# Two conditioned layers of gated attention, gated recurrent mixing and convolutional FFN

A Trainium2 kernel in raw Bass, and a series of changes to it. Each change is traced through the code, then its result is given.

The kernel runs two layers in a `Fori` loop on every engine, with every SBUF buffer at a fixed offset, many of them sharing memory. The sync engine streams weights through rings of slots, the scalar and GpSimd engines split them into high and low parts, and the tensor engine multiplies them into eight PSUM banks. The vector engine forms the conditioning vector in 24 `ada` units per layer: each pair of units fills one half of `asum`, and `ada_sums` on the tensor engine reduces that half into `bank[6]`. The memory of `asum` is the first two thirds of `hm`, which holds squares for `sum_squares` and chunks for the norms. Semaphores that count up through both layers order all of this, so most waits in the loop add a fixed amount per layer.

## The inputs

The reference program's inputs, by name, type and shape:

~~~text
x: float32 [1, 512, 1024]
c: float32 [1, 1024]
positions: int32 [1, 512]
norm1_g: float32 [2, 1024]
norm2_g: float32 [2, 1024]
ada_w: float32 [2, 1024, 6144]
ada_b: float32 [2, 6144]
w_in: float32 [2, 1024, 3360]
cmp_pos: float32 [2, 2, 32, 64]
cmp_w1: float32 [2, 2, 2048, 64]
cmp_w2: float32 [2, 2, 64, 64]
att_norm_g: float32 [2, 512]
m_conv_w: float32 [2, 4, 1024]
m_conv_b: float32 [2, 1024]
m_gate_b: float32 [2, 8]
m_norm_g: float32 [2, 512]
w_out: float32 [2, 1024, 1024]
ffn_up: float32 [2, 1024, 5632]
ffn_conv_w: float32 [2, 3, 2816]
ffn_conv_b: float32 [2, 2816]
ffn_down: float32 [2, 2816, 1024]
final_g: float32 [1024]
~~~

## The kernel

This version passes the check below. Parts that the changes do not touch are left out, as marked.

~~~python
from contextlib import ExitStack
import numpy as np
import concourse.bass as bass
from concourse import mybir
dt = mybir.dt
F32, F32R, BF16 = dt.float32, dt.float32r, dt.bfloat16
ALU = mybir.AluOpType
ACT = mybir.ActivationFunctionType
AX = mybir.AxisListType
P = 128
D = 1024
T = 512
L = 2
KD = D // P
TT = T // P
F = 2816
KF = F // P
NH, DH, NG = 8, 64, 2
R = NH // NG
MH, MD = 4, 128
MC, FC = 4, 3
HALF = 8
CB, CS = 32, 16
NC = (T - CB) // CS + 1
NCP = NC + 1
IN_COLS = 3360
EPS = 1e-6
NEG = -1e30
TINY = 1e-30
MSCALE = float(np.float32(MD ** -0.5))
C_Q, C_KC, C_VC, C_KS, C_VS, C_KW, C_VW, C_G = 0, 512, 640, 768, 896, 1024, 1152, 1280
C_MQK, C_MV, C_IF, C_MO = 1304, 2328, 2840, 2848
NGATE = 24
PARS = [("ada_b", 48), ("norm1_g", KD), ("norm2_g", KD), ("m_conv_w", 4 * KD), ("cmp_pos", CB),
        ("ffn_conv_b", KF), ("m_conv_b", KD), ("ffn_conv_w", 3 * KF), ("att_norm_g", KD // 2),
        ("m_norm_g", KD // 2)]
AB, N1, N2, MW, CP, FB, MB, FW, MG = (sum(n for _, n in PARS[:i]) for i in range(9))
NPAR = sum(n for _, n in PARS)
U_QKV, U_MV, U_MO, U_MQK, U_OUT, U_UP, U_DOWN, UNITS = 0, 6, 8, 10, 14, 18, 40, 52
SLOT = 2048
RAW, HI = 3, 2
AUNITS = 24
ARING = 4
EARLY = 8
DOWN_K = [(0, 8), (8, 15), (15, 22)]
BODY = 6
LOOPED = KF // BODY * BODY
CREDIT = 2
PB = 5
NJ = 16
J_K, J_X = 8, 12
T_BANK = (4, 5, 7, 6)
NW = NH * TT
W_OFF = [0, 512, 896, 1152]
W_ALL = 1280
def slot_need(u):
    return u - 2 if u >= RAW else (0, -2, -1)[u]
def build(nc, x, c, positions, norm1_g, norm2_g, ada_w, ada_b, w_in, cmp_pos, cmp_w1, cmp_w2,
          att_norm_g, m_conv_w, m_conv_b, m_gate_b, m_norm_g, w_out, ffn_up, ffn_conv_w,
          ffn_conv_b, ffn_down, final_g, out):
    ctx = ExitStack()
    with ctx:
        cursor = [16512]
        def place(name, shape, dtype=F32, at=None):
            size = int(np.prod(shape[1:])) * (2 if dtype == BF16 else 4)
            if at is None:
                at = cursor[0]
                cursor[0] += (size + 31) // 32 * 32
            return nc.alloc_sbuf_tensor_at(name, shape, dtype, offset=at)
        xT = place("xT", [P, KD, T])
        h_hi = place("h_hi", [P, KD, T], F32R)
        h_lo = place("h_lo", [P, KD, T], F32R)
        raw_at = cursor[0]
        w_raw = place("w_raw", [P, RAW, SLOT])
        w_lo = place("w_lo", [P, RAW, SLOT], F32R, at=raw_at)
        w_hi = place("w_hi", [P, HI, SLOT], F32R)
        rstd = place("rstd", [P, T])
        hm_at = cursor[0]
        hm = place("hm", [P, 3, T])
        asum = place("asum", [P, 2, T], at=hm_at)
        ident = place("ident", [P, P])
        identr = place("identr", [8, P], F32R)
        identb = place("identb", [P, P], BF16)
        tri = place("tri", [P, P], BF16)
        triT = place("triT", [P, P], BF16)
        ones = place("ones", [P, P])
        eps = place("eps", [P, 1])
        par_all = place("par_all", [P, 4, P])
        par = place("par", [P, NPAR])
        cact = place("cact", [P, KD])
        mod = place("mod", [P, 48])
        am = place("am", [P, 2, KD])
        cos = place("cos", [P, TT, 2, HALF])
        sin = place("sin", [P, TT, 2, HALF])
        cmask = place("cmask", [P, TT, NCP])
        gate_b = place("gate_b", [MH, L, 2])
        ada_at = cursor[0]
        a_raw = place("a_raw", [P, 2, SLOT])
        union = cursor[0]
        hid_hi = place("hid_hi", [P, KF, T], F32R)
        hid_lo = place("hid_lo", [P, KF, T], F32R)
        end = cursor[0]
        class Region:
            def __init__(self, at, stop):
                self.at, self.stop = at, stop
            def place(self, name, shape, dtype=F32):
                size = (int(np.prod(shape[1:])) * 4 + 31) // 32 * 32
                t = place(name, shape, dtype, at=self.at)
                self.at += size
                assert self.at <= self.stop, (name, self.at - self.stop)
                return t
        mix = Region(union, end)
        tok_at = mix.at
        tok = mix.place("tok", [P, NJ, TT, P])
        qk = place("qk", [P, NJ, T], F32R, at=tok_at)
        mw = place("mw", [P, 3, T], at=tok_at)
        mws = place("mws", [P, 2, W_ALL], at=tok_at + 3 * T * 4)
        v_sw = mix.place("v_sw", [P, TT, 2, NG, DH + 1])
        v_m = mix.place("v_m", [P, TT, MH, MD + 1])
        mixt_at = mix.at
        mixt = mix.place("mixt", [P, TT, D])
        a_mix = place("a_mix", [P, 2, SLOT], at=mixt_at)
        a_slot = [a_raw[:, 0, :], a_raw[:, 1, :], a_mix[:, 0, :], a_mix[:, 1, :]]
        mqk_at = mix.at
        mqk = mix.place("mqk", [P, 2 * MH, T])
        xab = place("xab", [P, 4, 2, CS // 2 * NCP], at=mqk_at)
        w1 = place("w1", [P, 2, CB // 2, DH], at=mqk_at + 8192)
        arow = mix.place("arow", [MH, T])
        late = mix.at
        pt = mix.place("pt", [P, 2, 2, T])
        rt = place("rt", [P, 2, 14, 2 * TT, HALF], at=late)
        pT = place("pT", [P, TT, 2, P], at=late)
        gif = mix.place("gif", [P, TT, NGATE + 2 * MH])
        xtok = place("xtok", [P, TT, D], at=tok_at)
        otok = place("otok", [P, TT, D], at=mixt_at)
        prow = place("prow", [P, 4, P], at=late)
        pos_i = place("pos_i", [P, TT], dt.int32, at=late + 4096)
        ang = place("ang", [P, TT, HALF], at=late + 4096 + 64)
        angn = place("angn", [P, TT, HALF], at=late + 4096 + 64 + 128)
        posf = place("posf", [P, TT], at=late + 4096 + 64 + 256)
        invf = place("invf", [P, HALF], at=late + 4096 + 64 + 288)
        over = place("over", [P, TT, HALF], at=late + 4096 + 64 + 320)
        att = Region(ada_at, union)
        ib, fb, fe, brow = (att.place(n, [MH, T]) for n in ("ib", "fb", "fe", "brow"))
        mrow = fe
        t12 = place("t12", [P, 2, 2, TT, DH], at=ada_at)
        sqb = place("sqb", [P, TT, DH], at=ada_at + 4096)
        gat = att.place("gat", [P, TT, NGATE])
        csc = place("csc", [P, TT, NH, NCP], at=hm_at)
        nrow = place("nrow", [8, 2, T], F32R, at=hm_at)
        hidk = att.place("hidk", [DH, NG, NCP])
        hidv = att.place("hidv", [DH, NG, 4, NCP])
        kcmp = att.place("kcmp", [P, NG, NCP])
        vcmp = att.place("vcmp", [P, NG, R, DH])
        w2 = att.place("w2", [DH, 2, DH])
        cmx = att.place("cmx", [P, TT, NH])
        csum = att.place("csum", [P, TT, NH])
        nmx = att.place("nmx", [P, 2, TT, R, 2])
        coef = att.place("coef", [P, 2, TT])
        acol = att.place("acol", [P, 2, TT, MH])
        den = att.place("den", [P, 2, 2])
        ssq = att.place("ssq", [P, TT, NH + MH])
        ssq2 = att.place("ssq2", [P, TT, NH + MH])
        sqj = att.place("sqj", [P, MD])
        ffn = Region(ada_at, union)
        fy = ffn.place("fy", [P, 2, T])
        ft = ffn.place("ft", [P, 2, T])
        psum = ctx.enter_context(nc.psum_tensor("psum", [P, 8, T], F32))
        bank = [psum[:, i, :] for i in range(8)]
        def sem(name):
            return ctx.enter_context(nc.semaphore(name))
        s_w = [sem(f"s_w{i}") for i in range(RAW)]
        s_a = [sem(f"s_a{i}") for i in range(ARING)]
        s_asum, s_ag = sem("s_asum"), sem("s_ag")
        s_cw = sem("s_cw")
        s_x, s_par, s_pos, s_out = sem("s_x"), sem("s_par"), sem("s_pos"), sem("s_out")
        s_const, s_ang, s_sin = sem("s_const"), sem("s_ang"), sem("s_sin")
        s_prT, s_pall, s_cact, s_xT = sem("s_prT"), sem("s_pall"), sem("s_cact"), sem("s_xT")
        s_hi, s_lo, s_used = sem("s_hi"), sem("s_lo"), sem("s_used")
        s_aused, s_mod = sem("s_aused"), sem("s_mod")
        s_sqa, s_sql, s_ss, s_rt = sem("s_sqa"), sem("s_sql"), sem("s_ss"), sem("s_rt")
        s_hm, s_hhi, s_hlo = sem("s_hm"), sem("s_hhi"), sem("s_hlo")
        s_proj = sem("s_proj")
        s_qev, s_pev, s_mvev, s_moev = (sem(n) for n in ("s_qev", "s_pev", "s_mvev", "s_moev"))
# ... lines 185 to 206 left out
        def pair(i):
            return bank[2 * i], bank[2 * i + 1]
        C_BANK = (6, 7, 4, 5)
        def score_bank(w):
            return 4 if w < NW // 2 and w % 2 else 6
        def beside(z):
            a = NW // 2 + z + (z + 2) // 3
            return [] if z >= 12 else [a, a + 1] if z % 3 == 0 else [a]
        def unit_used(eng, l, u):
            eng.wait_ge(s_used, l * UNITS + (u + 1 + CREDIT))
        def projected(eng, l, group, t):
            if t < TT - 1:
                eng.wait_ge(s_proj, l * 5 * (TT - 1) + group * (TT - 1) + t + 1)
            else:
                unit_used(eng, l, 2 * group + 1)
        ffw = ffn_conv_w.rearrange("l w (r q) -> l (w r) q", q=P)
# ... lines 223 to 242 left out
        CROW, FROW = where["c"], where["final_g"]
# ... lines 244 to 246 left out
        def _(sp):
# ... lines 248 to 251 left out
            def load(l, u, parts):
                sp.wait_ge(s_used, l * UNITS + slot_need(u) + CREDIT)
                for dst, src in parts:
                    sp.dma_start(dst, src).then_inc(s_w[u % RAW], 16)
            def slot(u, k, n):
                return w_raw[:, u % RAW, 0:k * n].rearrange("p (k n) -> p k n", k=k)
            def load_rows(l, u, w, col, n):
                half = (u % 2) * 4
                src = w.rearrange("l (k p) n -> l p k n", p=P)
                for i in range(2):
                    yield (slot(u, 4, n)[:, 2 * i:2 * i + 2, :],
                           src[l, :, half + 2 * i:half + 2 * i + 2, col:col + n])
            def load_cols(l, u, w, col, k0, k1):
                src = w.rearrange("l (k p) n -> l p k n", p=P)
                mid = (k1 - k0) // 2
                for a, b in ((0, mid), (mid, k1 - k0)):
                    yield slot(u, k1 - k0, 256)[:, a:b, :], src[l, :, k0 + a:k0 + b, col:col + 256]
            def load_ada(l, j):
                sp.wait_ge(s_aused, l * AUNITS + max(j - ARING + 1, 0) + CREDIT)
                sp.dma_start(a_slot[j % ARING].rearrange("p (k n) -> p k n", k=KD // 2),
                             ada_w.rearrange("l (k p) n -> l p k n", p=P)
                             [l, :, j % 2 * 4:j % 2 * 4 + 4, j // 2 * T:(j // 2 + 1) * T])\
                    .then_inc(s_a[j % ARING], 16)
            def load_w_in(l, u):
# ... lines 276 to 283 left out
                elif u < U_MQK:
                    load(l, u, load_rows(l, u, w_in, C_MV if u < U_MO else C_MO, 512))
                else:
                    load(l, u, load_cols(l, u, w_in, C_MQK + (u - U_MQK) * 256, 0, KD))
            def load_up(l, u, j):
                src = ffn_up.rearrange("l (k p) n -> l p k n", p=P)
                dst = w_raw[:, u % RAW, :].rearrange("p (k n) -> p k n", k=KD)
                load(l, u, [(dst[:, :, 0:P], src[l, :, :, bass.ds(j * P, P)]),
                            (dst[:, :, P:2 * P], src[l, :, :, bass.ds(j * P + F, P)])])
            with sp.Fori(0, L) as l:
# ... lines 294 to 308 left out
                for u in range(RAW, U_OUT):
# ... lines 310 to 312 left out
                    if u == 11:
                        sp.wait_ge(s_aused, l * AUNITS + AUNITS + CREDIT)
                        sp.dma_start(w2[:], cmp_w2.rearrange("l i j d -> l j i d")[l]).then_inc(s_cw, 16)
                for u in range(U_OUT, U_UP):
# ... lines 317 to 338 left out
        def _(pool):
# ... lines 340 to 359 left out
            def low(l, u, i=0):
                pool.wait_ge(s_hi, l * UNITS + i * BODY + (u + 1))
                g.tensor_tensor(w_lo[:, u % RAW, :], w_raw[:, u % RAW, :],
                                w_hi[:, u % HI, :].bitcast(F32), ALU.subtract).then_inc(s_lo, 1)
            def low_part(l, u, n):
                pool.wait_ge(s_hi, l * UNITS + u + 1)
                g.tensor_tensor(w_lo[:, u % RAW, 0:n], w_raw[:, u % RAW, 0:n],
                                w_hi[:, u % HI, 0:n].bitcast(F32), ALU.subtract).then_inc(s_lo, 1)
            def square(first, norm, c8):
                pool.wait_ge(s_xu, first + c8 + 1)
                if c8 == 0:
                    pool.wait_ge(s_ss, norm)
                    g.tensor_tensor(hm[:, 2, :], xT[:, 0, :], xT[:, 0, :], ALU.mult)
                else:
                    g.tensor_tensor(rstd[:], xT[:, c8, :], xT[:, c8, :], ALU.mult)
                    pool.drain()
                    g.tensor_tensor(hm[:, 2, :], hm[:, 2, :], rstd[:], ALU.add)
                if c8 == KD - 3:
                    pool.drain().then_inc(s_sqa, 1)
                else:
                    pool.drain()
            for c8 in range(KD - 2):
                square(0, 0, c8)
            with pool.Fori(0, L) as l:
                low(l, 0)
                pool.wait_ge(s_ss, 2 * l + 1)
                low(l, 1)
                g.memset(v_sw[:, :, :, :, DH:DH + 1], 1.0)
                g.memset(v_m[:, :, :, MD:MD + 1], 1.0)
                pool.drain().then_inc(s_vone, 1)
                for u in range(2, 16):
                    if u in (4, 5):
                        low_part(l, u, 4 * 288)
                    else:
                        low(l, u)
                for h in range(NH):
# ... lines 396 to 418 left out
                def hidden_low(l, f, i, idx):
                    pool.wait_ge(s_fhi, l * KF + i * BODY + (f + 1))
                    g.tensor_tensor(hid_lo[:, bass.ds(idx, 1), :], ft[:, f % 2:f % 2 + 1, :],
                                    hid_hi[:, bass.ds(idx, 1), :].bitcast(F32), ALU.subtract)\
                        .then_inc(s_flo, 1)
# ... lines 424 to 427 left out
                for f in range(LOOPED, KF):
                    if f + 2 + U_UP < U_DOWN:
                        low(l, U_UP + 2 + f)
                    else:
                        d = f + 2 + U_UP - U_DOWN
                        k0, k1 = DOWN_K[d % 3]
# ... lines 434 to 443 left out
        def _(act):
# ... lines 445 to 452 left out
            def rope_tables():
                act.wait_ge(s_ang, 1)
                for i in range(2):
                    s.activation(sin[:, :, i, :], ang[:], ACT.Sin)
                act.wait_ge(s_ang, 2)
                for i in range(2):
                    last = s.activation(cos[:, :, i, :], angn[:], ACT.Sin)
                last.then_inc(s_sin, 1)
                act.wait_ge(s_const, 1)
                s.activation(identr[:], ident[0:8, :], ACT.Copy)
            def last_squares(first, norm):
                for i in range(2):
                    act.wait_ge(s_xu, first + KD - 1 + i)
                    if i == 0:
                        act.wait_ge(s_ss, norm)
                    s.activation(hm[:, i, :], xT[:, KD - 2 + i, :], ACT.Square).then_inc(s_sql, 1)
            def high(l, u, i=0, n=SLOT):
                r = u % RAW
                before = u // RAW
                per = (UNITS + RAW - 1 - r) // RAW
                act.wait_ge(s_w[r], l * (32 * per) + i * (32 * BODY // RAW) + 32 * (before + 1))
                act.wait_ge(s_used, l * UNITS + i * BODY + (u - 1 + CREDIT))
                s.activation(w_hi[:, u % HI, 0:n], w_raw[:, r, 0:n], ACT.Copy).then_inc(s_hi, 1)
            def width(u):
                if u in (4, 5):
                    return 4 * 288
                if u >= U_DOWN:
                    k0, k1 = DOWN_K[(u - U_DOWN) % 3]
                    return (k1 - k0) * 256
                return SLOT
            def norm_root(norm):
                act.wait_ge(s_ss, norm + 1)
                s.activation(rstd[:], bank[7], ACT.Sqrt, bias=eps[:, 0:1], scale=1.0 / D).then_inc(s_rt, 1)
            def norm_high(chunks, shift):
                for c8 in range(KD):
                    act.wait_ge(s_hm, chunks + c8 + 1)
                    s.activation(h_hi[:, c8, :], hm[:, c8 % 3, :], ACT.Identity,
                                 bias=mod[:, shift + c8:shift + c8 + 1]).then_inc(s_hhi, 1)
            last_squares(0, 0)
            rope_tables()
            with act.Fori(0, L) as l:
# ... lines 494 to 497 left out
                def conv_first(c8):
                    s.activation(mqk[:, c8, :], bank[c8 % 4], ACT.Identity, bias=par[:, MB + c8:MB + c8 + 1],
                                 scale=par[:, MW + 3 * KD + c8:MW + 3 * KD + c8 + 1]).then_inc(s_cv1, 1)
                def conv_silu(c8):
                    act.wait_ge(s_cv2, l * 2 * MH + c8 + 1)
                    s.activation(mqk[:, c8, :], mqk[:, c8, :], ACT.Silu).then_inc(s_cv3, 1)
                def high_of(j, scale):
                    act.wait_ge(s_tp, l * NJ + (j - J_K + 4 if j >= J_K else j + 8) + 1)
                    b = T_BANK[(j - J_K + 4 if j >= J_K else j + 8) % 4]
                    s.activation(qk[:, j, :], bank[b], ACT.Copy, scale=scale).then_inc(s_thi, 1)
                for u in range(U_OUT):
# ... lines 509 to 553 left out
                def max_rows(g):
                    act.wait_ge(s_nr, l * 2 + g + 1)
                    s.activation(nrow[:, g, :], bank[6][0:8, :], ACT.Copy).then_inc(s_nrow, 1)
# ... lines 557 to 624 left out
        def _(dve):
            v = nc.vector
            PI = 3.1415925
# ... lines 628 to 639 left out
            MAGIC = 12582912.0
# ... lines 641 to 645 left out
                v.scalar_tensor_tensor(out=ang[:], in0=angn[:], scalar=-step, in1=ang[:], op0=ALU.mult, op1=ALU.add)
            dve.drain()
            v.tensor_scalar(angn[:], ang[:], float(np.pi / 2), None, ALU.add)
            v.tensor_scalar(ang[:], ang[:], PI, -PI, ALU.min, ALU.max)
            dve.drain().then_inc(s_ang, 1)
            v.tensor_scalar(over[:], angn[:], PI, -float(2 * np.pi), ALU.is_gt, ALU.mult)
            dve.drain()
            v.tensor_tensor(angn[:], angn[:], over[:], ALU.add)
            dve.drain()
            v.tensor_scalar(angn[:], angn[:], PI, -PI, ALU.min, ALU.max)
            dve.drain().then_inc(s_ang, 1)
            dve.wait_ge(s_prT, 1)
            for i in range(4):
                last = v.tensor_copy(par_all[:, i, 0:tile_rows[i]], bank[7][:, i * P:i * P + tile_rows[i]])
            last.then_inc(s_pall, 1)
            for c8 in range(KD):
                dve.wait_ge(s_xT, c8 + 1)
                v.tensor_copy(xT[:, c8, :], bank[c8 % 6]).then_inc(s_xu, 1)
            dve.drain()
            def norm(l, n, chunks, which):
                dve.wait_ge(s_rt, n + 1)
                v.reciprocal(rstd[:], rstd[:])
                dve.drain()
                shift = (0, 24)[which]
                for c8 in range(KD + 1):
                    if c8 < KD:
                        if c8 >= 3:
                            dve.wait_ge(s_hlo, chunks + c8 - 2)
                        v.scalar_tensor_tensor(out=hm[:, c8 % 3, :], in0=xT[:, c8, :],
                                               scalar=am[:, which, c8:c8 + 1], in1=rstd[:],
                                               op0=ALU.mult, op1=ALU.mult).then_inc(s_hm, 1)
                    if c8 >= 1:
                        b = c8 - 1
                        dve.wait_ge(s_hhi, chunks + b + 1)
                        v.scalar_tensor_tensor(out=h_lo[:, b, :], in0=hm[:, b % 3, :],
                                               scalar=mod[:, shift + b:shift + b + 1],
                                               in1=h_hi[:, b, :].bitcast(F32),
                                               op0=ALU.add, op1=ALU.subtract).then_inc(s_hlo, 1)
            def x_update(l, gate):
                for q in range(4):
                    unit_used(dve, l, U_OUT + q if gate == 16 else U_DOWN + 3 * q + 2)
                    for e in range(2):
                        c8 = 2 * q + e
                        ps = (pair((q + 2) % 3) if gate == 16 else pair((q + 1) % 3))[e]
                        v.scalar_tensor_tensor(out=xT[:, c8, :], in0=ps, scalar=mod[:, gate + c8:gate + c8 + 1],
                                               in1=xT[:, c8, :], op0=ALU.mult, op1=ALU.add).then_inc(s_xu, 1)
            def ada(l, j):
                g, cols = j // 2, a_slot[j % ARING].rearrange("p (k n) -> p k n", k=KD // 2)
                if j % 2 == 0:
                    dve.drain()
                    dve.wait_ge(*((s_ag, l * (AUNITS // 2) + g - 1) if g >= 2 else (s_ss, 2 * l + 1)))
                dve.wait_ge(s_a[j % ARING], l * (16 * AUNITS // ARING) + 16 * (j // ARING + 1))
                for kk in range(KD // 2):
                    k, dst = j % 2 * (KD // 2) + kk, asum[:, g % 2, :]
                    if k == 0:
                        last = v.tensor_scalar(dst, cols[:, kk, :], cact[:, k:k + 1], None, ALU.mult)
                    else:
                        last = v.scalar_tensor_tensor(out=dst, in0=cols[:, kk, :], scalar=cact[:, k:k + 1], in1=dst,
                                                      op0=ALU.mult, op1=ALU.add)
                    if kk == KD // 2 - 1:
                        last.then_inc(s_aused, 1)
                    if k < KD - 1:
                        dve.drain()
                    else:
                        dve.drain().then_inc(s_asum, 1)
            dve.wait_ge(s_cact, 1)
            with dve.Fori(0, L) as l:
                flat = par_all[:].rearrange("p a b -> p (a b)")
                at = 0
                for name, n in PARS:
                    v.tensor_copy(par[:, at:at + n], flat[:, bass.ds(l * step_of[name] + where[name], n)])
                    at += n
                dve.drain()
                for j in range(EARLY):
                    ada(l, j)
                dve.wait_ge(s_ag, l * (AUNITS // 2) + EARLY // 2)
                v.tensor_tensor(mod[:, 0:16], bank[6][:, 0:16], par[:, AB:AB + 16], ALU.add)
                dve.drain()
                v.scalar_tensor_tensor(out=am[:, 0, :], in0=mod[:, 8:16], scalar=1.0, in1=par[:, N1:N1 + KD],
                                       op0=ALU.add, op1=ALU.mult)
                dve.drain().then_inc(s_mod, 1)
                norm(l, 2 * l, 2 * KD * l, 0)
                def doubled(j, t, src):
                    return v.tensor_copy(tok[:, j:j + NG, t, :].rearrange("p g (s d) -> p g s d", s=2),
                                         src.rearrange("p (g s d) -> p g s d", g=NG, s=1)
                                         .broadcast_to([P, NG, 2, DH]))
                for j in range(EARLY, 16):
                    ada(l, j)
                for i in range(TT, 3 * TT):
                    group, t = i // TT, i % TT
                    if i == 2 * TT:
                        for j in range(16, 20):
                            ada(l, j)
                    projected(dve, l, group, t)
                    ps = bank[i % PB]
                    if group == 1:
                        doubled(J_X, t, ps[:, 0:128])
                        doubled(J_X + 2, t, ps[:, 128:256])
                        doubled(J_K, t, ps[:, 256:384])
                        last = v.tensor_copy(v_sw[:, t, 0, :, 0:DH],
                                             ps[:, 384:512].rearrange("p (g d) -> p g d", g=NG))
                    else:
                        doubled(J_K + 2, t, ps[:, 0:128])
                        v.tensor_copy(v_sw[:, t, 1, :, 0:DH], ps[:, 128:256].rearrange("p (g d) -> p g d", g=NG))
                        last = v.tensor_copy(gif[:, t, :], ps[:, 256:288])
                    last.then_inc(s_pev, 1)
                dve.drain()
                dve.wait_ge(s_sin, 1)
                dve.wait_ge(s_qev, l * TT + TT)
                heads = tok[:, 0:14].rearrange("p j t (s d) -> p j (t s) d", d=DH)
                x1, x2 = heads[:, :, :, 0:HALF], heads[:, :, :, HALF:2 * HALF]
                cosb, sinb = (m[:].rearrange("p t s d -> p (t s) d").unsqueeze(1)
                              .broadcast_to([P, 14, 2 * TT, HALF]) for m in (cos, sin))
                v.tensor_tensor(rt[:, 0], x1, sinb, ALU.mult)
                v.tensor_tensor(rt[:, 1], x2, sinb, ALU.mult)
                dve.drain()
                v.tensor_tensor(x1, x1, cosb, ALU.mult)
                v.tensor_tensor(x2, x2, cosb, ALU.mult)
                dve.drain()
                v.tensor_tensor(x1, x1, rt[:, 1], ALU.subtract)
                v.tensor_tensor(x2, x2, rt[:, 0], ALU.add)
                dve.drain().then_inc(s_rope, 1)
                for j in range(20, AUNITS):
                    ada(l, j)
                for t in range(TT):
                    projected(dve, l, 3, t)
                    v.tensor_copy(v_m[:, t, :, 0:MD], bank[t].rearrange("p (h d) -> p h d", h=MH))\
                        .then_inc(s_mvev, 1)
                dve.wait_ge(s_ag, l * (AUNITS // 2) + AUNITS // 2)
                v.tensor_tensor(mod[:, 16:48], bank[6][:, 16:48], par[:, AB + 16:AB + 48], ALU.add)
                v.memset(hidk[:], 0.0)
                v.memset(hidv[:], 0.0)
                v.memset(vcmp[:], 0.0)
                dve.drain()
                v.scalar_tensor_tensor(out=am[:, 1, :], in0=mod[:, 32:40], scalar=1.0, in1=par[:, N2:N2 + KD],
                                       op0=ALU.add, op1=ALU.mult)
                dve.drain().then_inc(s_mod, 1)
                dve.wait_ge(s_ift, l + 1)
                v.tensor_scalar(ib[:], bank[5][0:MH, :], gate_b[:, bass.ds(l, 1), 0:1].rearrange("h a b -> h (a b)"),
                                None, ALU.add)
                v.tensor_scalar(fb[:], bank[7][0:MH, :], gate_b[:, bass.ds(l, 1), 1:2].rearrange("h a b -> h (a b)"),
                                None, ALU.add)
                dve.drain()
                v.scalar_tensor_tensor(out=fe[:], in0=fb[:], scalar=-1.0, in1=fb[:], op0=ALU.mult, op1=ALU.max)
                dve.drain().then_inc(s_ib, 1)
                for n in range(4):
                    dve.wait_ge(s_tp, l * NJ + n + 1)
                    for half in range(2):
                        p0, p1 = half * DH, (half + 1) * DH
                        src = bank[T_BANK[n]][p0:p1, :].rearrange("p (n c s) -> p n c s", s=2, c=CS // 2)
                        for ab in range(2):
                            col = CP + n // 2 * CS + ab * (CS // 2)
                            last = v.tensor_tensor(
                                xab[p0:p1, n, ab, :].rearrange("p (n c) -> p n c", c=CS // 2), src[:, :, :, half],
                                par[p0:p1, col:col + CS // 2].unsqueeze(1).broadcast_to([DH, NCP, CS // 2]),
                                ALU.add)
                    last.then_inc(s_tev, 1)
                for n in range(4):
                    dve.wait_ge(s_thi, l * (NJ - 4) + n + 1)
                    v.tensor_tensor(qk[:, J_X + n, :], bank[T_BANK[n]], qk[:, J_K + n, :].bitcast(F32),
                                    ALU.subtract).then_inc(s_tev, 1)
                for h in range(NH):
                    dve.wait_ge(s_thi, l * (NJ - 4) + 4 + h + 1)
                    low = qk[DH:P, h, :]
                    v.scalar_tensor_tensor(out=low, in0=bank[T_BANK[h % 4]][DH:P, :], scalar=DH ** -0.5,
                                           in1=low.bitcast(F32), op0=ALU.mult, op1=ALU.subtract).then_inc(s_tev, 1)
                def conv_rest(c0):
                    for k in (2, 1, 0):
                        sh = MC - 1 - k
                        for c8 in (c0, c0 + 1):
                            if k == 2:
                                dve.wait_ge(s_cv1, l * 2 * MH + c8 + 1)
                            last = v.scalar_tensor_tensor(
                                out=mqk[:, c8, sh:T], in0=bank[c8 % 4][:, 0:T - sh],
                                scalar=par[:, MW + k * KD + c8:MW + k * KD + c8 + 1], in1=mqk[:, c8, sh:T],
                                op0=ALU.mult, op1=ALU.add)
                            if k == 0:
                                last.then_inc(s_cv2, 1)
                        if k:
# ... lines 825 to 882 left out
                def maxima(w):
                    h, t = w // TT, w % TT
                    b, n = score_bank(w), (t + 1) * P
                    dve.wait_ge(s_S, l * NW + w + 1)
                    v.tensor_reduce(out=nmx[:, h // R, t, h % R, :], in_=psum[:, b:b + 2, 0:n],
                                    axis=AX.X, op=ALU.max, negate=True).then_inc(s_nm, 1)
# ... lines 889 to 905 left out
                def squares(h):
                    dve.wait_ge(s_comb, l * NH + h + 1)
                    v.tensor_reduce(out=ssq[:, :, h], in_=sqb[:], axis=AX.X, op=ALU.add).then_inc(s_asq, 1)
# ... lines 909 to 992 left out
        def _(pe):
# ... lines 994 to 1009 left out
            def ada_sums(l, g):
                pe.wait_ge(s_asum, l * (AUNITS // 2) + g + 1)
                for i in range(4):
                    last = m(bank[6][:, 4 * g + i:4 * g + i + 1], asum[:, g % 2, i * P:(i + 1) * P], ones[:, 0:1],
                             start=True, stop=True)
                last.then_inc(s_ag, 1)
            def sum_squares(n):
                pe.wait_ge(s_sqa, n + 1)
                m(bank[7], ones[:], hm[:, 2, :], start=True, stop=False)
                for i in range(2):
                    pe.wait_ge(s_sql, 2 * n + 1 + i)
                    last = m(bank[7], ones[:], hm[:, i, :], start=False, stop=(i == 1))
                last.then_inc(s_ss, 1)
            def three(ps, l_hi, l_lo, r_hi, r_lo, first, last):
                m(ps, l_hi, r_hi, start=first, stop=False)
                m(ps, l_hi, r_lo, start=False, stop=False)
                return m(ps, l_lo, r_hi, start=False, stop=last)
            def tile_free(l, group, t):
                if group < 3:
                    b = group * TT + t - PB
                    if b >= TT:
                        pe.wait_ge(s_pev, l * 2 * TT + b - TT + 1)
                    elif b >= 0:
                        pe.wait_ge(s_qev, l * TT + b + 1)
                elif group == 3:
                    last = max(i for i in range(3 * TT) if i % PB == t)
                    pe.wait_ge(s_pev, l * 2 * TT + last - TT + 1)
                else:
                    pe.wait_ge(s_mvev, l * TT + t + 1)
            def token_unit(l, u, n, between=None):
                group = u // 2
                pe.wait_ge(s_lo, l * UNITS + u + 1)
                for kk in range(4):
# ... lines 1043 to 1045 left out
                    for t in range(TT):
                        if k == 0:
                            tile_free(l, group, t)
                        tile = slice(t * P, (t + 1) * P)
                        b = (group * TT + t) % PB if group < 3 else t
                        last = three(bank[b][:, 0:n], h_hi[:, k, tile], h_lo[:, k, tile],
                                     w_hi[:, u % HI, kk * n:(kk + 1) * n], w_lo[:, u % RAW, kk * n:(kk + 1) * n],
# ... lines 1053 to 1072 left out
            def h_of(k):
                return h_hi[:, k, :], h_lo[:, k, :]
            with pe.Fori(0, L) as l:
# ... lines 1076 to 1080 left out
                def beside_ada(u):
                    def between(kk):
                        if (u, kk) in ada_at_step:
                            ada_sums(l, ada_at_step[u, kk])
                    return between
                for u in range(U_MV):
                    token_unit(l, u, 512 if u < 4 else 288, beside_ada(u))
                def transpose_chunk(n):
                    j = (J_X + n, J_K + n - 4, n - 8, n - 8)[n // 4]
# ... lines 1090 to 1093 left out
                    elif n == 3:
                        pe.wait_ge(s_mod, l * 2 + 2)
                    else:
                        pe.wait_ge(s_tev, l * NJ + n - 3)
                    for t in range(TT):
# ... lines 1099 to 1101 left out
                def gate_rows():
                    pe.wait_ge(s_pev, l * 2 * TT + 2 * TT)
                    for i, b in enumerate((5, 7)):
                        for t in range(TT):
                            last = nc.tensor.transpose(bank[b][0:MH, t * P:(t + 1) * P],
                                                       gif[:, t, NGATE + i * MH:NGATE + (i + 1) * MH], ident[:])
                    last.then_inc(s_ift, 1)
                def compress(n):
                    for c16 in range(CB // 2):
                        ab, cc = c16 // (CS // 2), c16 % (CS // 2)
                        x3 = xab[:, n, ab, :].rearrange("p (n c) -> p n c", c=CS // 2)
                        last = m(bank[4][0:DH, n * NCP:n * NCP + NC], w1[:, n // 2, c16, :],
                                 x3[:, ab:ab + NC, cc], start=(c16 == 0), stop=(c16 == CB // 2 - 1))
                    if n == 3:
                        last.then_inc(s_hid, 1)
# ... lines 1117 to 1126 left out
                def compressed_scores(t):
                    if t == 0:
                        pe.wait_ge(s_cmpev, l + 1)
                    for h in range(NH):
                        last = m(bank[4 + t][:, h * NCP:(h + 1) * NCP], qk[:, h, t * P:(t + 1) * P].bitcast(F32),
                                 kcmp[:, h // R, :], start=True, stop=True)
                    last.then_inc(s_cS, 1)
                def compressed_transposes(t):
                    pe.wait_ge(s_cexp, l * TT + TT)
                    for g in range(NG):
                        at = (t % 2) * 256 + g * P
                        last = nc.tensor.transpose(bank[4 + t // 2][:, at:at + P],
                                                   csc[:, t, g * R:(g + 1) * R, :].rearrange("p r n -> p (r n)"),
                                                   ident[:])
                    last.then_inc(s_cT, 1)
                def compressed_outputs(t):
                    pe.wait_ge(s_cTev, l * 2 + (2 if t >= 2 else t // 2 + 1))
                    for g in range(NG):
                        last = m(bank[C_BANK[t]][:, g * R * DH:(g + 1) * R * DH], pT[:, t, g, :],
                                 vcmp[:, g].rearrange("p r d -> p (r d)"), start=True, stop=True)
                    last.then_inc(s_cO, 1)
                def gate_columns():
                    pe.wait_ge(s_rows, l + 1)
                    pe.wait_ge(s_cev, l * TT + 1)
                    for i, rows in enumerate((ib, mrow)):
                        for t in range(TT):
                            last = m(bank[6][:, i * 16 + t * MH:i * 16 + (t + 1) * MH],
                                     rows[:, t * P:(t + 1) * P], ident[0:MH, 0:MH], start=True, stop=True)
                    last.then_inc(s_col, 1)
# ... lines 1156 to 1173 left out
                def max_rows(g):
                    pe.wait_ge(s_nm, l * NW + (g + 1) * NW // 2)
                    for t in range(TT):
                        last = nc.tensor.transpose(bank[6][0:8, t * P:(t + 1) * P],
                                                   nmx[:, g, t].rearrange("p h b -> p (h b)"), ident[:])
                    last.then_inc(s_nr, 1)
                def beside_mo1(kk):
                    if kk == 0:
                        gate_rows()
                    for n in (2 * kk, 2 * kk + 1):
                        transpose_chunk(n)
                def beside_mo2(kk):
                    for n in (8 + 2 * kk, 9 + 2 * kk):
                        transpose_chunk(n)
                def beside_mqk(i, kk):
# ... lines 1189 to 1200 left out
                    elif i == 2:
                        if kk in (5, 6):
                            compressed_transposes(2 * (kk - 5))
                            compressed_transposes(2 * (kk - 5) + 1)
                    else:
                        if kk in (0, 1):
                            compressed_outputs(2 * kk)
# ... lines 1208 to 1216 left out
                for i in range(4):
                    u = U_MQK + i
                    pe.wait_ge(s_lo, l * UNITS + u + 1)
                    if i < 2:
                        pe.wait_ge(s_moev, l * TT + 2 * i + 2)
                    else:
                        pe.wait_ge(s_cv2, l * 2 * MH + 2 * i - 2)
                    column_unit(u, (bank[2 * i % 4], bank[(2 * i + 1) % 4]), KD, h_of, True, True,
# ... lines 1225 to 1248 left out
                def values(z):
                    h, kb = z // TT, z % TT
                    pe.wait_ge(s_exp, l * NW + z + 1)
                    if kb == 0:
                        if h == 0:
                            pe.wait_ge(s_nm, l * NW + NW // 2)
                        else:
                            pe.wait_ge(s_gated, l * NH + h)
                    for br in range(2):
# ... lines 1258 to 1311 left out
                for q in range(4):
# ... lines 1313 to 1316 left out
                    def mixed(kk):
                        pe.wait_ge(s_mlo, l * KD + kk + 1)
                    column_unit(u, pair((q + 2) % 3), KD, h_of, True, True, mixed if q == 0 else None)
                sum_squares(2 * l + 1)
                def up(l, f, i):
# ... lines 1322 to 1336 left out
                for d in range(UNITS - U_DOWN):
# ... lines 1338 to 1340 left out
                    if d % 3 == 0:
                        if q < 3:
                            pe.wait_ge(s_fv, l * KF + 20 + q + CREDIT)
                        else:
                            pe.wait_ge(s_xu, 2 * KD + 2 * KD * l + 2)
                    def made(kk):
                        pe.wait_ge(s_flo, l * KF + k0 + kk + 1 + CREDIT)
                    column_unit(u, pair((q + 1) % 3), k1 - k0,
                                lambda kk: (hid_hi[:, k0 + kk, :], hid_lo[:, k0 + kk, :]),
                                d % 3 == 0, d % 3 == 2, made if q == 0 else None)
            sum_squares(2 * L)
            for c8 in range(KD):
# ... lines 1353 to 1359 left out
NAMES = ["x", "c", "positions", "norm1_g", "norm2_g", "ada_w", "ada_b", "w_in", "cmp_pos", "cmp_w1", "cmp_w2",
         "att_norm_g", "m_conv_w", "m_conv_b", "m_gate_b", "m_norm_g", "w_out", "ffn_up", "ffn_conv_w",
         "ffn_conv_b", "ffn_down", "final_g"]
def kernel(**inputs):
# ... lines 1364 to 1367 left out
    for name in NAMES:
        a = np.ascontiguousarray(inputs[name])
        arrays[f"in_{name}"] = a
        args.append(nc.dram_tensor(f"in_{name}", a.shape, dt.from_np(a.dtype), kind="ExternalInput").ap())
    out = nc.dram_tensor("out", (1, T, D), F32, kind="ExternalOutput").ap()
# ... lines 1373 to 1376 left out
~~~

## The check

Each version is built for the chip and then run in the instruction-level simulator with its race detector on. The run must end, and the outputs must be finite and agree with the reference within bounds. A version can fail by a data race (a PSUM bank conflict among them), a semaphore race, a deadlock, NaN or inf, wrong values, a read of memory that it has not written, or a refusal by the build. The simulator fills memory that was never written with NaN and refuses most reads of bytes that still belong to an earlier tile.

## Change 1, to the kernel above

~~~diff
--- before.py
+++ after.py
@@ -693,7 +693,8 @@
                 g, cols = j // 2, a_slot[j % ARING].rearrange("p (k n) -> p k n", k=KD // 2)
                 if j % 2 == 0:
                     dve.drain()
-                    dve.wait_ge(*((s_ag, l * (AUNITS // 2) + g - 1) if g >= 2 else (s_ss, 2 * l + 1)))
+                    if g >= 2:
+                        dve.wait_ge(s_ag, l * (AUNITS // 2) + g - 1)
                 dve.wait_ge(s_a[j % ARING], l * (16 * AUNITS // ARING) + 16 * (j // ARING + 1))
                 for kk in range(KD // 2):
                     k, dst = j % 2 * (KD // 2) + kk, asum[:, g % 2, :]
@@ -716,6 +717,7 @@
                     v.tensor_copy(par[:, at:at + n], flat[:, bass.ds(l * step_of[name] + where[name], n)])
                     at += n
                 dve.drain()
+                dve.wait_ge(s_ss, 2 * l + 1)
                 for j in range(EARLY):
                     ada(l, j)
                 dve.wait_ge(s_ag, l * (AUNITS // 2) + EARLY // 2)
@@ -765,8 +767,6 @@
                 v.tensor_tensor(x1, x1, rt[:, 1], ALU.subtract)
                 v.tensor_tensor(x2, x2, rt[:, 0], ALU.add)
                 dve.drain().then_inc(s_rope, 1)
-                for j in range(20, AUNITS):
-                    ada(l, j)
                 for t in range(TT):
                     projected(dve, l, 3, t)
                     v.tensor_copy(v_m[:, t, :, 0:MD], bank[t].rearrange("p (h d) -> p h d", h=MH))\
~~~

The change moves the `s_ss` wait from `ada` to a single wait before the `EARLY` loop, keeps the `s_ag` wait for `g >= 2`, and takes out the `ada` loop over 20 to `AUNITS`. Two things are to be checked: whether `asum` is first written only after `sum_squares` has read `hm`, and whether `s_asum`, `s_ag` and `s_aused` reach every per-layer count that is waited for.

`asum` is placed at `hm_at` and covers `hm[:, 0:2, :]`. The last matmul of `sum_squares(n)` raises `s_ss` to n + 1, and the Trainium skill's page "TensorE: Matmul & The Clock Gate" states that matmuls complete in program order, so all three reads of `hm` are then done. The vector engine passes `dve.wait_ge(s_ss, 2 * l + 1)` before any `ada` call of the layer, so the first place holds.

The calls left per layer cover j of 0 to 7, 8 to 15 and 16 to 19: 20 units, ten groups. `s_asum` therefore stands at 10 in layer 0. `ada_sums(l, 10)` waits for 11, so the tensor engine stops there and `s_ag` cannot pass 10. The vector engine's next `ada` belongs to layer 1. Before it stand `projected(dve, l, 3, t)`, which waits for tensor engine progress, and the wait for `s_ag` of 12. Neither engine can free the other. The sync engine's wait for `s_aused` of 24 plus `CREDIT` also lacks four.

Verdict: it deadlocks.

Result: the version deadlocked.

~~~text
DeadlockException: Deadlock detected!
simulate(): machine quiescent with 43 timeline(s) still parked — deadlock:
  core 0 I-1035: parked on SemWait { wait: SyncWait { sync_type: semaphore, id: 121, ant_name: Some("s_hi"), wait_mode: sem_ge_reg, wait_value: None, wait_reg: Some("Pool_tmp_1032") }, receive_overhead_ns: 35 }
  core 0 I-1037: parked on DeviceAcquire { device: Engine { engine: Pool, component: WAIT_STAGE }, role: OTHER, parts: DeviceParts { mask: 65535, mode: 0 } }
  core 0 I-1603: parked on SemWait { wait: SyncWait { sync_type: semaphore, id: 123, ant_name: Some("s_used"), wait_mode: sem_ge_reg, wait_value: None, wait_reg: Some("Activation_tmp_1600") }, receive_overhead_ns: 8 }
[cut]
~~~

## Change 2, to the kernel above

~~~diff
--- before.py
+++ after.py
@@ -693,7 +693,8 @@
                 g, cols = j // 2, a_slot[j % ARING].rearrange("p (k n) -> p k n", k=KD // 2)
                 if j % 2 == 0:
                     dve.drain()
-                    dve.wait_ge(*((s_ag, l * (AUNITS // 2) + g - 1) if g >= 2 else (s_ss, 2 * l + 1)))
+                    if g >= 2:
+                        dve.wait_ge(s_ag, l * (AUNITS // 2) + g - 1)
                 dve.wait_ge(s_a[j % ARING], l * (16 * AUNITS // ARING) + 16 * (j // ARING + 1))
                 for kk in range(KD // 2):
                     k, dst = j % 2 * (KD // 2) + kk, asum[:, g % 2, :]
@@ -716,6 +717,7 @@
                     v.tensor_copy(par[:, at:at + n], flat[:, bass.ds(l * step_of[name] + where[name], n)])
                     at += n
                 dve.drain()
+                dve.wait_ge(s_ss, 2 * l + 1)
                 for j in range(EARLY):
                     ada(l, j)
                 dve.wait_ge(s_ag, l * (AUNITS // 2) + EARLY // 2)
~~~

The change takes the `s_ss` wait out of `ada`, where groups 0 and 1 made it, and places it once per layer before the `EARLY` loop. Two things are to be checked: whether every write of `asum` over `hm` follows the matmuls of `sum_squares` that read `hm`, and whether groups 0 and 1 write `asum` only after the previous layer's `ada_sums` has read it.

`asum` shares the bytes of `hm[:, 0:2, :]`. The scalar engine's squares there raise `s_sql`, `sum_squares` waits for them, and its last matmul raises `s_ss`. By the Trainium skill's page "TensorE: Matmul & The Clock Gate", matmuls complete in program order, so `s_ss` at 2l + 1 covers those writes and all three reads. The new `dve.wait_ge(s_ss, 2 * l + 1)` precedes `ada(l, 0)` in the vector engine's stream, hence every group's write. Only `dve.drain()` lay between this point and the old wait, so the wait needs nothing new.

In each layer the vector engine waits for `s_ag` of `l * (AUNITS // 2) + AUNITS // 2`, all 12 groups, before it writes `mod[:, 16:48]`. Layer 1's groups 0 and 1 come after that, so both halves of `asum` have been read. Within a layer, group g of 2 or more waits for `s_ag` of 12l + g - 1, the increment of group g - 2, the last reader of the same half. No write overtakes a read.

Verdict: it passes the check.

Result: the version passed the check.

## Change 3, to the kernel above

~~~diff
--- before.py
+++ after.py
@@ -771,6 +771,8 @@
                     projected(dve, l, 3, t)
                     v.tensor_copy(v_m[:, t, :, 0:MD], bank[t].rearrange("p (h d) -> p h d", h=MH))\
                         .then_inc(s_mvev, 1)
+                for j in range(20, AUNITS):
+                    ada(l, j)
                 dve.wait_ge(s_ag, l * (AUNITS // 2) + AUNITS // 2)
                 v.tensor_tensor(mod[:, 16:48], bank[6][:, 16:48], par[:, AB + 16:AB + 48], ALU.add)
                 v.memset(hidk[:], 0.0)
~~~

The change adds an `ada` loop over 20 to `AUNITS` after the `v_m` copies, beside the one that follows the rotary step. Two things are to be checked: whether each write of `asum[:, g % 2, :]` in the added loop follows the `ada_sums` read of that half, and whether the per-layer increments of `s_asum` and `s_aused` equal those their waiters assume.

Group 11 is units 22 and 23, and 11 % 2 puts it in `asum[:, 1, :]`. The loop after the rotary step fills that half and raises `s_asum`; the four matmuls of `ada_sums(l, 11)` then read it, and the last one makes `s_ag` 12 in layer 0. The added loop reaches `ada(l, 22)` with the same g, and its guard is `s_ag` of g - 1 = 10. That is the increment of group 9, the reader before group 11 on this half.

No other wait on that path counts group 11's read: `projected` looks at `s_proj` and `s_used` of units 6 and 7, and nothing printed puts `ada_sums(l, 11)` ahead of the end of unit 7; the `s_a` wait for 96 was met in the first pass, and the wait for `s_ag` of 12 comes after the loop. The multiply into `asum[:, 1, :]` is therefore unordered against the tensor engine's read, a data race.

The counts are a second fault: 28 increments of `s_aused` and 14 of `s_asum` per layer, where the waiters step by 24 and 12. An `ada_sums` wait passes too early from that only in layer 1, after the race in layer 0.

Verdict: it fails with a data race.

Result: the version failed with a data race.

~~~text
RaceCondition: Single-core race (core 0)
WRITE(asum_57) without proper synchronization with prior op READ(asum_57) which is PE instruction #468, but this WRITE is only synchronized with PE instructions through #467.
Prior Instruction I-4569 :  PE Matmult wait:S[s_asum]>=R[PE_tmp_4566] out=[dt.float32@psum_set+3116:[[4096, 128], [1, 1]]] in=[dt.float32@ones_63_set:[[128, 128], [1, 1]], dt.float32@asum_57_set+512:[[1024, 128], [1, 128]]] start_tensor_calc=True stop_tensor_calc=True tile_size=(128, 128) tile_position=(0, 0) 
[cut]
~~~
